# A change to a kernel

A Trainium2 kernel in raw Bass. Each change is traced through the code before it is run; then its result is given, and at the end why.

## The inputs

From the reference program:

~~~python
D_MODEL = 1024
BATCH = 1
SEQ = 256
DEPTH = 2
GRID_W = 64
CTX_LEN = 256
D_MIX = D_MODEL
F_GROUPS = 4
F_GROUP_DIM = 64
F_WIDTH = F_GROUPS * F_GROUP_DIM
MLA_HEADS = 8
QK_NOPE_DIM = 64
QK_ROPE_DIM = 32
V_HEAD_DIM = 64
MLA_WIDTH = MLA_HEADS * V_HEAD_DIM
Q_LORA_RANK = 256
KV_LORA_RANK = 128
CONV_WIDTH = D_MIX - F_WIDTH - MLA_WIDTH
CONV_KERNEL = 31
D_IN = F_WIDTH + Q_LORA_RANK + KV_LORA_RANK + QK_ROPE_DIM + 2 * CONV_WIDTH
SPLITS = (F_WIDTH,
          F_WIDTH + Q_LORA_RANK,
          F_WIDTH + Q_LORA_RANK + KV_LORA_RANK,
          F_WIDTH + Q_LORA_RANK + KV_LORA_RANK + QK_ROPE_DIM)
D_FF = 4 * D_MODEL
N_MOD = 6
ROPE_BASE = 10000.0
ROPE_AXIS_DIM = QK_ROPE_DIM // 2
ATTN_SCALE = (QK_NOPE_DIM + QK_ROPE_DIM) ** -0.5
Q_BLOCK = 128
EPS = 1e-6
DEPTH_2 = 1
N_BRANCH = 3
MIX_W = D_MODEL // 2
RWKV_HEAD = 64
RWKV_HEADS = MIX_W // RWKV_HEAD
RWKV_DECAY_RANK = 64
RWKV_A_RANK = 64
RWKV_G_RANK = 128
RWKV_GN_EPS = RWKV_HEAD * 1e-5
S5_GROUP = 16
def setup_inputs(seed=0):
    out = dict(first_inputs(seed))
    for name, value in second_inputs(seed + 1).items():
        if name != "x":
            out[name + "_2"] = value
    return out
def setup_inputs(seed=0):
    import zlib
    import numpy as np
    out = dict(_drawn_inputs(seed))
    spreads = {}
    factors = {'norm1_g': 3.886,
     'q_norm_g': 8.0,
     'kv_norm_g': 8.0,
     'b_dw': 8.0,
     'conv_ln_g': 4.95,
     'conv_ln_b': 8.0,
     'norm_mix_2': 3.165,
     'rw_w_up_2': 2.75,
     'rw_a0_2': 5.663,
     'rw_k_k_2': 64.0,
     'rw_k_a_2': 7.025,
     'rw_ln_w_2': 37.313,
     'rw_ln_b_2': 41.993,
     's5_a_re_2': 64.0,
     's5_a_im_2': 38.024,
     's5_b_re_2': 52.368,
     's5_b_im_2': 54.104,
     's5_c_re_2': 54.04,
     's5_c_im_2': 52.2,
     's5_log_step_2': 42.744,
     's5_b_glu_2': 64.0,
     'gla_norm_2': 7.646,
     'norm_mem_2': 8.0,
     'norm_xattn_2': 8.0,
     'norm_ffn_2': 17.091,
     'ffn_conv_b_2': 17.455,
     'norm_final_2': 7.968}
    for name, (base, spread) in spreads.items():
        noise = np.random.default_rng([zlib.crc32(name.encode()), seed]).standard_normal(out[name].shape)
        drawn = base * np.exp(spread * noise) if base else spread * noise
        out[name] = __import__('jax').numpy.asarray(drawn.astype(out[name].dtype))
    for name, factor in factors.items():
        out[name] = (out[name] * factor).astype(out[name].dtype)
    return out
~~~

## The kernel

This version passes the check below. Parts that the changes do not touch are left out, as marked.

~~~python
from contextlib import ExitStack
import numpy as np
import concourse.bass as bass
from concourse import mybir
F32 = mybir.dt.float32
ALU = mybir.AluOpType
ACT = mybir.ActivationFunctionType
AX = mybir.AxisListType.X
P = 128
T = 256
D = 1024
KD = D // P
LAYERS = 2
N_MOD = 6 * KD
HEADS, NOPE, ROPE, DV = 8, 64, 32, 64
# ... lines 16 to 25 left out
DFF = 4 * D
ATTN_SCALE = float(NOPE + ROPE) ** -0.5
MIX = 512
RH, RD = 8, 64
CHUNK = 64
NCH = T // CHUNK
# ... lines 32 to 38 left out
TILES_PER_CHUNK = 16
MOD_BLOCKS = N_MOD // 4
MOD_FIRST = 2 * KD // 4
# ... lines 42 to 46 left out
TAPS_EARLY = 46
# ... lines 48 to 57 stand in the diff
        for n in range(cols // P):
            for k in range(rows // P):
                out.append(((name, layer, n, k), array, layer, [(r0 + k * P, P, c0 + n * P, P)]))
    def z_tile(l, n, k):
# ... lines 62 to 69 left out
            return [(k * P, P, F_COLS + (n - 4) * P, P)]
# ... lines 71 to 76 stand in the diff
        for k in range(KD):
# ... lines 78 to 81 left out
    for l in range(LAYERS):
# ... lines 83 to 105 left out
        for n in range(WO_EARLY):
            for k in range(6):
                out.append((("wo", l, n, k), "w_o", l, [(k * P, P, n * P, P)]))
        gemm("pw2", "w_pw2", l, DC, DC)
# ... lines 110 to 117 stand in the diff
        out.append((("gkd", 0, 0, k), "w_in_2", 0, [(k * P, P, GLA0 + 1024, 16)]))
# ... lines 119 to 164 left out
for _n, _l, _c in VECTORS:
# ... lines 166 to 177 stand in the diff
    t["ones"] = np.ones((P, P))
# ... lines 179 to 184 left out
    norm = 1.0 / np.sqrt(T * 64)
    t["cn"] = (np.cos(ang) * norm).reshape(2, P, T).transpose(1, 0, 2).reshape(P, 2 * T)
    t["sn"] = (-np.sin(ang) * norm).reshape(2, P, T).transpose(1, 0, 2).reshape(P, 2 * T)
    pos = np.arange(T)
# ... lines 189 to 191 left out
    rope[64:96, :T] = 1.0
# ... lines 193 to 199 stand in the diff
    t["m_dt"] = (r < c) & (c // 16 == r // 16)
# ... lines 201 to 207 left out
    return np.concatenate([t[n] for n, _ in TABLES], 1).astype(np.float32)
def two_blocks(nc, weights, vectors, table_in, x_in, ctx_in, mem_in, c_in, s5b_in, s5c_in, out):
    stream = weight_stream()
    at = {key: i for i, (key, _, _, _) in enumerate(stream)}
    n_chunks = len(stream) // TILES_PER_CHUNK
    with ExitStack() as ctx:
        def sb(name, shape, dt=F32):
            return ctx.enter_context(nc.sbuf_tensor(name, shape, dt))
        def sem(name):
            return ctx.enter_context(nc.semaphore(name))
        xT = sb("xT", [P, KD, 2 * T])
        hT = sb("hT", [P, KD, 2 * T])
        ring = sb("ring", [P, SLOTS, TILES_PER_CHUNK, P])
        arena = sb("arena", [P, 16, 4 * T])
        aux = sb("aux", [P, 7, 4 * T])
        spare = sb("spare", [P, 4, 4 * T])
        tab = sb("tab", [P, NTAB])
        vec = sb("vec", [P, NCOL])
        modc = sb("modc", [P, LAYERS, N_MOD, 2])
        gain = sb("gain", [P, 2 * LAYERS, KD, 2])
# ... lines 228 to 234 left out
        def table(name):
            a, b = TAB[name]
            return tab[:, a:b]
# ... lines 238 to 242 left out
        flat = arena[:, :, :].rearrange("p a b -> p (a b)")
        hid = flat.rearrange("p (n t) -> p n t", n=DFF // P)
# ... lines 245 to 258 left out
        auxf = aux[:, :, :].rearrange("p a b -> p (a b)")
        sq = auxf[:, 0:4096].rearrange("p (n t) -> p n t", n=8)
# ... lines 261 to 263 left out
        fyT = auxf[:, 5632:6656].rearrange("p (n t) -> p n t", n=2)
# ... lines 265 to 273 stand in the diff
            return spare[:, i, :].rearrange("p (n t) -> p n t", t=T)
        xs = slice(T, 2 * T)
# ... lines 276 to 280 left out
        g_log, g_b = page(7)[:, 0:2, :], page(7)[:, 2:4, :]
# ... lines 282 to 287 left out
        s5b = spare[:, 0, :].rearrange("p (r n c) -> p r n c", r=2, n=S5T)
        s5bb = spare[:, 1, :].rearrange("p (r n c) -> p r n c", r=2, n=S5T)
        s5bt = spare[:, 2, :].rearrange("p (r g m) -> p r g m", r=2, g=4)
        s5c = spare[:, 3, :].rearrange("p (r n c) -> p r n c", r=2, n=S5T)
# ... lines 292 to 296 left out
        r_r, r_k, r_v, r_wg, r_lw, r_a, r_g, r_kk, r_b, r_e, r_at, r_kh, r_rt, r_a2, r_k2, r_bon = [page(i) for i in range(16)]
# ... lines 298 to 321 left out
        landed = [sem(f"slot{s}_landed") for s in range(SLOTS)]
        chunks_used = sem("chunks_used")
        names = ("small_loaded", "x_loaded", "stored", "act_order", "dve_order", "pool_order")
        names += ("silu_c", "squares", "h_ready", "ctx_scaled", "h_ctx_ready", "lora_squares", "cq_ready", "ckv_ready", "kr_turned", "kr_spread",
                  "q_nope", "max_ready", "prob_ready", "sum_ready", "conv_scaled", "conv_done", "conv_centred", "conv_act", "hidden",
# ... lines 327 to 333 stand in the diff
            b, n = plan[key]
            eng.wait_ge(bank_full[b], n)
        def taken(eng, key):
            b, n = plan[key]
            eng.wait_ge(bank_free[b], n)
        def bank(key):
            return ps[:, plan[key][0], :]
        def signaller(eng, order):
            count = {}
            def did(ins, name=None, key=None, wait=True):
                s = bank_free[plan[key][0]] if key is not None else S[name or order]
                at_key = ("bank", plan[key][0]) if key is not None else (name or order)
                ins.then_inc(s, 1)
                if wait:
                    if key is not None:
                        eng.wait_ge(s, plan[key][1])
                    else:
                        count[at_key] = count.get(at_key, 0) + 1
                        eng.wait_ge(s, count[at_key])
                elif key is None:
                    count[at_key] = count.get(at_key, 0) + 1
                return ins
            return did
        def side(l):
            return slice(0, 2 * T) if l == 0 else slice(T, 2 * T)
        def sides(l):
            return (0, 1) if l == 0 else (1,)
# ... lines 361 to 370 left out
        kept_turns = nc.dram_tensor("kept_turns", (P, 4, 2, 4 * T), F32).ap()
# ... lines 372 to 374 left out
        def _(pe):
# ... lines 376 to 379 left out
            def open_bank(key, pool="run"):
                b = pools[pool][turn[pool] % len(pools[pool])]
                turn[pool] += 1
                if uses[b]:
                    pe.wait_ge(bank_free[b], uses[b])
                uses[b] += 1
                plan[key] = (b, uses[b])
                return ps[:, b, :]
            def weight(key, wide=1):
                i = at[key]
                c, j = divmod(i, TILES_PER_CHUNK)
                while state["chunk"] < c:
                    if state["chunk"] >= 0:
                        state["owed"] += 1
                    state["chunk"] += 1
                    n = state["chunk"]
                    pe.wait_ge(landed[n % SLOTS], 16 * (n // SLOTS + 1))
                assert state["chunk"] == c
                if wide > 1:
                    assert j + wide <= TILES_PER_CHUNK
                    return ring[:, c % SLOTS, j:j + wide, :].rearrange("p a b -> p (a b)")
                return ring[:, c % SLOTS, j, :]
            def mm(o_, lhsT, rhs, start=True, stop=True, done=None):
                ins = nc.tensor.matmul(o_, lhsT, rhs, start=start, stop=stop, skip_group_check=True)
                if done is not None:
                    ins.then_inc(bank_full[plan[done][0]], 1)
                elif state["owed"]:
                    ins.then_inc(chunks_used, state["owed"])
                    state["owed"] = 0
            def gemm(name, l, n, K, rhs, o_, key, m=P, ready=None):
                for k in range(K):
                    if ready is not None:
                        ready(k)
                    w = weight((name, l, n, k))
                    mm(o_, w[:, 0:m], rhs(k), k == 0, k == K - 1, key if k == K - 1 else None)
# ... lines 415 to 439 left out
            def norm_stat_step(key, norm, k, s, K=KD):
                if k == 0:
                    open_bank(key, "hold")
                pe.wait_ge(S["squares"], KD * norm + k + 1)
                mm(bank(key)[:, s], ones, sq[:, k, s], k == 0, k == K - 1, key if k == K - 1 else None)
# ... lines 445 to 452 left out
            for l in range(LAYERS):
                s = side(l)
                for i, n in enumerate(Z_ORDER):
                    key = ("z", l, n)
                    sz = slice(0, 2 * T) if n in (2, 3) else s
# ... lines 458 to 464 stand in the diff
                    if l == 0:
# ... lines 466 to 574 left out
                for n in range(2):
                    key = ("pw2", l, n)
                    o_ = open_bank(key)
                    gemm("pw2", l, n, 2, lambda k: cact[:, k, s], o_[:, s], key,
                         ready=lambda k: pe.wait_ge(S["conv_act"], 2 * l + k + 1))
                for n in range(2):
                    taken(pe, ("pw2", l, n))
                for n in range(KD + 2):
                    if n < KD:
# ... lines 584 to 586 left out
                        for k in range(6 if early else 0, KD):
# ... lines 588 to 616 stand in the diff
            def hs(k):
# ... lines 618 to 778 left out
            def product(name, lhs, rhs, needs=()):
                for half in range(2):
                    for nd in needs:
                        taken(pe, (nd, half))
                    blocks((name, half), lhs, rhs, (2 * half, 2 * half + 1))
# ... lines 784 to 924 left out
        def _(act):
# ... lines 926 to 929 left out
            def squares(k, s, src_ready=None):
                if src_ready is not None:
                    taken(act, src_ready)
                did(f(sq[:, k, s], xT[:, k, s], ACT.Square), "squares", wait=False)
# ... lines 934 to 941 left out
            def table_of(func):
                did(f(warm[:, 0:1], eps6, func))
            root(("st", 0), rinv, slice(0, 2 * T), 1.0 / D)
            def mod_rows_out(l, q):
                key = ("modp", l, q)
                finished(act, key)
                did(f(mod_rows[:, q % 2, :], bank(key), ACT.Copy), key=key, wait=False)
            for q in range(MOD_FIRST):
                mod_rows_out(0, q)
            def modulated(norm, l, g, which, s_list):
                for k in range(KD):
                    act.wait_ge(S["scaled"], KD * norm + k + 1)
                    if k == 0:
                        act.wait_ge(S["gains"], norm + 1)
                    for sd in s_list:
# ... lines 957 to 962 stand in the diff
                    root(("st", 2), rinv, slice(0, 2 * T), 1.0 / D)
                if l == 0:
                    modulated(0, 0, 0, 0, (0, 1))
                else:
                    modulated(2, 1, 2, 0, (1,))
                    for k in range(KD):
                        act.wait_ge(S["ctx_scaled"], k + 1)
                        did(f(hT[:, k, 0:T], hT[:, k, 0:T], ACT.Identity, bias=modc[:, 1, k, 0:1], scale=gain[:, 2, k, 0:1]),
                            "h_ctx_ready", wait=False)
# ... lines 972 to 1039 left out
                for k in range(2):
                    act.wait_ge(S["conv_scaled"], 2 * l + k + 1)
                    did(f(cact[:, k, s], conv[:, k, s], ACT.Silu, bias=col("conv_ln_b", l, k),
                          scale=col("conv_ln_g", l, k)), "conv_act")
# ... lines 1044 to 1046 left out
                table_of(ACT.Sqrt)
# ... lines 1048 to 1081 stand in the diff
            def flat2(pg, half):
                return pg[:, 2 * half:2 * half + 2, :].rearrange("p a t -> p (a t)")
            def copied(key, dst, func=ACT.Copy, n=T, m=P, wait=False, **kw):
                finished(act, key)
                did(f(dst, bank(key)[0:m, 0:n], func, **kw), key=key, wait=wait)
# ... lines 1087 to 1168 left out
            def product(name, dst):
                for half in range(2):
                    copied((name, half), flat2(dst, half), n=512)
# ... lines 1172 to 1240 left out
        def _(pool):
            did = signaller(pool, "pool_order")
            for l in range(LAYERS):
# ... lines 1244 to 1247 left out
                for t in range(len(todo)):
                    nk = key_tiles(todo[t][2]) * P
# ... lines 1250 to 1263 stand in the diff
                        S[f"s5_back{g % 2}"], 16)
            for i in range(2):
                pool.wait_ge(S[f"s5_spilled{i}"], 32)
# ... lines 1267 to 1296 left out
        def _(dve):
# ... lines 1298 to 1310 left out
            def scaled(norm, s, key, name="scaled"):
                taken(dve, key)
                did(v.reciprocal(rinv[:, s], rinv[:, s]))
                for k in range(KD):
                    did(v.tensor_tensor(hT[:, k, s], xT[:, k, s], rinv[:, s], ALU.mult), name, wait=False)
# ... lines 1316 to 1322 stand in the diff
                did(ts(q[2], q[2], 1.0 / (2 * np.pi), None, ALU.mult))
# ... lines 1324 to 1342 left out
                did(tt(q[12], q[9], ar, ALU.mult))
# ... lines 1344 to 1379 stand in the diff
            for l in range(LAYERS):
# ... lines 1381 to 1460 left out
                taken(dve, ("cvar", l))
# ... lines 1462 to 1469 stand in the diff
                            ss = slice(sd * T, (sd + 1) * T)
                            ins = v.scalar_tensor_tensor(xT[:, n, ss], bank(key)[:, ss],
                                                         modc[:, l, gate + n, sd:sd + 1], xT[:, n, ss], ALU.mult, ALU.add)
                            did(ins, key=key if sd == 1 else None, wait=False)
                residual("wo", 2 * KD)
# ... lines 1475 to 1483 stand in the diff
                return pg[:, 2 * half:2 * half + 2, :].rearrange("p a t -> p (a t)")
# ... lines 1485 to 1491 left out
            for k in range(KD):
                did(stt(hT[:, k, xs], xT[:, k, xs], both[:, k:k + 1], rinv2[:, 0:T], ALU.mult, ALU.mult), "h2_ready", wait=False)
# ... lines 1494 to 1517 left out
            did(stt(g_tmp[:, :, :], g_log[:, :, :], -1.0, g_log[:, :, :], ALU.mult, ALU.max), "gla_dve")
# ... lines 1519 to 1526 stand in the diff
# ... lines 1527 to 1610 left out
            for n in range(4):
                did(stt(r_bon[:, n, :], r_r[:, n, :], col("rw_r_k_2", 0, n), r_k[:, n, :], ALU.mult, ALU.mult),
# ... lines 1613 to 1620 stand in the diff
                recip(flat2(r_e, half))
# ... lines 1622 to 1752 left out
            for k in range(KD):
                did(stt(xT[:, k, xs], xT[:, k, xs], col("norm_final_2", 0, k), rinv[:, xs], ALU.mult, ALU.mult), "result",
                    wait=False)
        @block.sync
# ... lines 1757 to 1763 stand in the diff
            for c in range(n_first):
                sp.dma_start(ring[:, c, :, :], weights[c, :, :, :]).then_inc(landed[c], 16)
            with sp.Fori(1, n_chunks // SLOTS) as i:
                for c in range(SLOTS):
                    sp.wait_ge(chunks_used, i * SLOTS + (c - SLOTS + 1))
                    sp.dma_start(ring[:, c, :, :], weights[i * SLOTS + c, :, :, :]).then_inc(landed[c], 16)
            sp.wait_ge(S["result"], KD)
            sp.dma_start(out, xT[:, :, T:2 * T]).then_inc(S["stored"], 16)
            sp.wait_ge(S["stored"], 16)
# ... lines 1773 to 1776 left out
    for key, array, layer, pieces in weight_stream():
# ... lines 1778 to 1784 left out
        parts, width = [], 0
# ... lines 1786 to 1823 left out
    for name, order in (("s5_b_re_2", (0, 1, 2)), ("s5_b_im_2", (0, 1, 2)), ("s5_c_re_2", (0, 2, 1)), ("s5_c_im_2", (0, 2, 1))):
# ... lines 1825 to 1833 left out
    out = nc.dram_tensor("result", (P, KD, T), F32, kind="ExternalOutput").ap()
# ... lines 1835 to 1839 left out
~~~

## The check

Each version is built for the chip and then run in the instruction-level simulator with its race detector on. The run must end, and the outputs must be finite and agree with the reference within bounds. A version can fail by a data race, a semaphore race, a deadlock, NaN or inf, wrong values, a read of memory that it has not written, or a refusal by the build. The simulator fills memory that was never written with NaN and refuses most reads of bytes that still belong to an earlier tile. The race detector takes semaphore waits and drains, with what follows from them, as order. Queue order serves between TensorE's matmuls and transposes, except in the row-tile case below; on another engine it does not order a compute instruction's write after an earlier compute instruction's read, whatever the distance. It also counts as data races, when nothing orders them, two engines on one PSUM bank and 32-partition quadrant, reads included; two matmuls from different row tiles of one tiling mode into one bank and quadrant; and two Pool instructions in which different Q7 cores both read or both write the same 16 partitions, the cores being counted from each operand's start partition. A wait on an engine's compute instruction covers its earlier compute instructions. Most reads of SBUF or PSUM bytes last written under another tensor's name are refused, padding included.

## Change 1, to the kernel above

~~~diff
--- before.py
+++ after.py
@@ -48,10 +48,24 @@
 BRANCH_ORDER = [(n, b) for n in range(3) for b in (1, 2)] + [(n, 0) for n in range(3)]
 BRANCH_ORDER += [(n, b) for n in range(3, D // 128) for b in (1, 2, 0)]
 LAG = 3
-SLOTS = 5
+SLOTS = 4
 ROUND = 12582912.0
 TWO_PI = 6.2831850
 DECAY = float(np.exp(-0.5))
+PAIRS1 = DFF // P // 2
+PAIRS2 = KD // 2
+PRODUCTS = (("a11", "b11"), ("a12", "b21"), ("s4", "b22"), ("s1", "t1"), ("s3", "t3"), ("s2", "t2"), ("a22", "t4"))
+PLACE = {"p1": 0, "p2": 1, "p3": 2, "p5": 3, "p7": 4, "p6": 5, "p4": 6}
+ROLES = {"a11": 0, "a12": 1, "s1": 2, "a22": 3}
+SUMS = {"s2": 0, "s3": 1, "s4": 2}
+def mlp_order(l):
+    halves = 2 if l == 0 else 1
+    per = PAIRS1 // halves
+    out = []
+    for hf in range(halves):
+        out += [("m1", hf, p, 0, 1) for p in range(hf * per, hf * per + per)]
+        out += [("m2", hf, p, g, per // 4) for p in range(PAIRS2) for g in range(per // 4)]
+    return out
 def weight_stream():
     out = []
     def gemm(name, array, layer, rows, cols, n_tiles=None, r0=0, c0=0):
@@ -71,6 +85,9 @@
         return [(k * P, P, A_COLS + (n - 6) * P, P)]
     def aligned():
         while len(out) % 4:
+            out.append((("pad", len(out)), None, 0, []))
+    def whole():
+        while len(out) % TILES_PER_CHUNK:
             out.append((("pad", len(out)), None, 0, []))
     def mod(l, q):
         aligned()
@@ -110,8 +127,16 @@
         for n in range(KD):
             for k in range(6 if n < WO_EARLY else 0, KD):
                 out.append((("wo", l, n, k), "w_o", l, [(k * P, P, n * P, P)]))
-        gemm("mlp1", "w_mlp1", l, D, DFF)
-        gemm("mlp2", "w_mlp2", l, DFF, D)
+        whole()
+        for what, hf, p, g, n in mlp_order(l):
+            for role in range(4):
+                for j in range(4):
+                    c = 2 * p + role // 2
+                    if what == "m1":
+                        r, array = j + 4 * (role % 2), "w_mlp1"
+                    else:
+                        r, array = 2 * (4 * (n * hf + g) + j) + role % 2, "w_mlp2"
+                    out.append(((what, l, hf, p, g, role, j), array, l, [(r * P, P, c * P, P)]))
     gemm("glain", "w_in_2", 0, D, 1024, c0=GLA0)
     gemm("glago", "w_in_2", 0, D, MIX, c0=GLA0 + 1024 + 16)
     for k in range(KD):
@@ -166,12 +191,13 @@
     COL[_n, _l or 0] = NCOL
     NCOL += _c
 TABLES = [("ident", P), ("ones", P), ("headones", P), ("dft", 2 * P), ("cn", 2 * T), ("sn", 2 * T), ("rope", 2 * T),
-          ("scan", 4 * T), ("eye", 64), ("m_d", 64), ("m_dt", 64), ("m_o", 64), ("m_lt", 64), ("m_le", 64),
-          ("pos", T), ("pick", 2), ("quarter", 1), ("eps6", 1), ("eps12", 1), ("epsgn", 1), ("eps5", 1)]
+          ("scan", T), ("eye", 64), ("m_d", 64), ("m_dt", 64), ("m_o", 64), ("m_lt", 64), ("m_le", 64),
+          ("pick", 2), ("quarter", 1), ("eps6", 1), ("eps12", 1), ("epsgn", 1), ("eps5", 1), ("pos", T)]
 TAB, NTAB = {}, 0
 for _n, _c in TABLES:
     TAB[_n] = (NTAB, NTAB + _c)
     NTAB += _c
+NTAB -= T
 def tables():
     t = {}
     t["ident"] = np.eye(P)
@@ -193,7 +219,7 @@
     rope[64:96, T:] = np.concatenate([np.cos(ang), np.cos(ang)], 0)
     rope[96:128, T:] = np.concatenate([-np.sin(ang), np.sin(ang)], 0)
     t["rope"] = rope
-    t["scan"] = np.broadcast_to((np.arange(4 * T) % CHUNK != 0).astype(float), (P, 4 * T))
+    t["scan"] = np.broadcast_to((np.arange(T) % CHUNK != 0).astype(float), (P, T))
     r, c = (np.arange(P) % 64)[:, None], np.arange(64)[None, :]
     t["eye"] = (r == c)
     t["m_d"] = (c < r) & (c // 16 == r // 16)
@@ -265,9 +291,45 @@
         mod_rows = fyT
         roped = auxf[:, 6656:7168]
         small2 = sb("small2", [P, 20, 16])
+        sums = sb("sums", [P, 2, 3, 512])
         pend = sb("pend", [P, 4, NCH])
         gend = sb("gend", [P, 2, NCH])
         raw = sb("raw", [P, 2, T + 1])
+        rawf = raw[:, :, :].rearrange("p a t -> p (a t)")
+        quads = [(l,) + step for l in range(LAYERS) for step in mlp_order(l)]
+        quad_chunk = [at[(what, l, hf, p, g, 0, 0)] // TILES_PER_CHUNK for l, what, hf, p, g, _ in quads]
+        quad_first = {(l, hf, what, p, g): n for n, (l, what, hf, p, g, _) in enumerate(quads)}
+        def width(l):
+            return T if l == 0 else T // 2
+        def half_a(l):
+            return slice(0, T) if l == 0 else slice(T, T + P)
+        def half_b(l):
+            return slice(T, 2 * T) if l == 0 else slice(T + P, 2 * T)
+        def h_form(l, f):
+            if l == 0:
+                return spare[:, f, :].rearrange("p (j t) -> p j t", t=T)
+            return hT[:, 2 * f:2 * f + 2, 0:T].rearrange("p a (b t) -> p a b t", t=P)
+        def h_form_tile(l, f, j):
+            if l == 0:
+                return spare[:, f, j * T:(j + 1) * T]
+            return hT[:, 2 * f + j // 2, (j % 2) * P:(j % 2) * P + P]
+        def h_quarter(l, i, tokens):
+            a = hT[:, 4 * i:4 * i + 4, tokens]
+            return a if l == 0 else a.rearrange("p (a b) t -> p a b t", b=2)
+        def hid_tile(l, n):
+            w = 2 * width(l)
+            return flat[:, n * w:(n + 1) * w]
+        def hid_form(l, f, kp):
+            w = width(l)
+            o_ = 8 * T * 2 * 2 + (4 * kp + f) * w
+            return flat[:, o_:o_ + w]
+        def scratch(l, i):
+            w = width(l)
+            if l == 0:
+                return auxf[:, 4096 + i * w:4096 + (i + 1) * w]
+            if i < 4:
+                return rawf[:, i * w:(i + 1) * w]
+            return auxf[:, 6144 + (i - 4) * w:6144 + (i - 3) * w]
         def page(i):
             return arena[:, i, :].rearrange("p (n t) -> p n t", t=T)
         def spage(i):
@@ -327,7 +389,7 @@
                   "x1_square", "x1_root", "h2_ready", "s5_loaded", "mem_loaded", "mem_squares", "mem_ready", "mem_kept", "mem_back", "scaled",
                   "gla_dve", "gla_act", "gla_done", "s5_act", "s5_dve", "s5_turn", "s5_tabs", "s5_scanned", "s5_states", "s5_states_v", "s5_spilled0", "s5_spilled1", "s5_back0", "s5_back1",
                   "s5_gelu", "y_s5_ready", "rw_shifted", "rw_squash", "rw_dve", "rw_act", "y_rw_ready", "merged",
-                  "xmax", "xprob", "fconv", "fsilu", "fgate", "gains", "conv_first", "result")
+                  "pos_loaded", "h_half", "h_forms", "quad_sums", "first_product", "hid_forms", "x_next", "xmax", "xprob", "fconv", "fsilu", "fgate", "gains", "conv_first", "result")
         S = {n: sem(n) for n in names}
         plan = {}
         def finished(eng, key):
@@ -458,7 +520,7 @@
                     o_ = open_bank(key)
                     def ready(k, i=i, n=n, l=l):
                         if i == 0:
-                            pe.wait_ge(S["h_ready"], KD * 2 * l + k + 1)
+                            pe.wait_ge(S["h_ready"], KD * l + k + 1)
                         if n == 2 and l == 1:
                             pe.wait_ge(S["h_ctx_ready"], k + 1)
                     gemm("z", l, n, KD, lambda k: hT[:, k, sz], o_[:, sz], key, ready=ready)
@@ -588,29 +650,64 @@
                             mm(o_[:, s], weight(("wo", l, n, k)), hT[:, k, s], k == 0, k == KD - 1, key if k == KD - 1 else None)
                     if n >= 2:
                         norm_stat_step(("st", 2 * l + 1), 2 * l + 1, n - 2, s)
-                for n in range(DFF // P):
-                    key = ("m1", l, n)
-                    o_ = open_bank(key)
-                    def ready(k, n=n, l=l):
+                per = PAIRS1 // (2 if l == 0 else 1)
+                last_half = 1 if l == 0 else 0
+                def h_act(form, j, first, l=l):
+                    if form == "b11":
+                        if first:
+                            pe.wait_ge(S["h_half"], (16 if l else 0) + j + 1)
+                        return hT[:, j, half_a(l)]
+                    if form in ("b21", "b22"):
+                        if first:
+                            pe.wait_ge(S["h_half"], (16 if l else 0) + (8 if form == "b22" and l == 0 else 4) + j + 1)
+                        return hT[:, 4 + j, half_a(l) if form == "b21" else half_b(l)]
+                    f = ("t1", "t3", "t2", "t4").index(form)
+                    if first and j == 0:
+                        pe.wait_ge(S["h_forms"], 4 * l + f + 1)
+                    return h_form_tile(l, f, j)
+                def hid_act(form, kp, hf, first, l=l):
+                    w = width(l)
+                    done = PAIRS1 * l + per * hf + kp + 1
+                    if form in ("b11", "b21", "b22"):
+                        if first and form == "b11":
+                            pe.wait_ge(S["hidden"], done)
+                        o_ = hid_tile(l, 2 * kp + (form != "b11"))
+                        return o_[:, w:2 * w] if form == "b22" else o_[:, 0:w]
+                    if first and form == "t1":
+                        pe.wait_ge(S["hid_forms"], done)
+                    return hid_form(l, ("t1", "t3", "t2", "t4").index(form), kp)
+                def stat_of_x(n, l=l):
+                    if l == 0:
+                        norm_stat_step(("st", 2), 2, n, slice(0, 2 * T))
+                    else:
                         if n == 0:
-                            pe.wait_ge(S["h_ready"], KD * (2 * l + 1) + k + 1)
-                    gemm("mlp1", l, n, KD, lambda k: hT[:, k, s], o_[:, s], key, ready=ready)
-                for n in range(KD + 2):
-                    if n < KD:
-                        key = ("m2", l, n)
-                        o_ = open_bank(key)
-                        def ready(k, n=n, l=l):
-                            if n == 0:
-                                pe.wait_ge(S["hidden"], DFF // P * l + k + 1)
-                        gemm("mlp2", l, n, DFF // P, lambda k: hid[:, k, s], o_[:, s], key, ready=ready)
-                    if n >= 2 and l == 0:
-                        norm_stat_step(("st", 2), 2, n - 2, slice(0, 2 * T))
-                    if n >= 2 and l == 1:
-                        k = n - 2
-                        if k == 0:
                             open_bank(("st", 4), "hold")
-                        pe.wait_ge(S["squares"], KD * 4 + 2 * k + 2)
-                        mm(bank(("st", 4)), ones, sq[:, k, :], k == 0, k == KD - 1, ("st", 4) if k == KD - 1 else None)
+                        pe.wait_ge(S["squares"], KD * 4 + 2 * n + 2)
+                        mm(bank(("st", 4)), ones, sq[:, n, :], n == 0, n == KD - 1, ("st", 4) if n == KD - 1 else None)
+                for what, hf, p, g, groups in mlp_order(l):
+                    n_quad = quad_first[l, hf, what, p, g]
+                    w = width(l)
+                    for i, (wf, af) in enumerate(PRODUCTS):
+                        b, o = divmod(i * w, 512)
+                        key = (what, l, hf, p, b)
+                        if g == 0 and o == 0:
+                            open_bank(key)
+                        closes = g == groups - 1 and (o + w == 512 or i == 6)
+                        for j in range(4):
+                            rhs = h_act(af, j, hf == 0 and p == 0) if what == "m1" else hid_act(af, 4 * g + j, hf, p == 0)
+                            if wf in ROLES:
+                                lhsT = weight((what, l, hf, p, g, ROLES[wf], j))
+                            else:
+                                lhsT = sums[:, n_quad % 2, SUMS[wf], j * P:(j + 1) * P]
+                            if i == 2 and j == 0:
+                                pe.wait_ge(S["quad_sums"], n_quad + 1)
+                            mm(bank(key)[:, o:o + w], lhsT, rhs, g == 0 and o == 0 and j == 0, g == groups - 1 and j == 3,
+                               key if closes and j == 3 else None)
+                    if what == "m2" and hf == last_half and g == 0 and p:
+                        stat_of_x(2 * p - 2)
+                        stat_of_x(2 * p - 1)
+                stat_of_x(KD - 2)
+                stat_of_x(KD - 1)
             pools["run"].append(7)
             gate_list = iter([("gateA", n, n) for n in range(14)] + [("gateB", n, 14 + n) for n in range(4)]
                              + [("gateC", n, 18 + n) for n in range(6)])
@@ -957,6 +1054,20 @@
                         o_ = hT[:, k, sd * T:(sd + 1) * T]
                         did(f(o_, o_, ACT.Identity, bias=modc[:, l, which + k, sd:sd + 1], scale=gain[:, g, k, sd:sd + 1]),
                             "h_ready" if sd == 1 else None, wait=False)
+            def modulated_halves(l):
+                norm = 2 * l + 1
+                act.wait_ge(S["gains"], norm + 1)
+                order = [(k, 0) for k in range(KD)] + [(k, 1) for k in (4, 5, 6, 7, 0, 1, 2, 3)] if l == 0 else [(k, 1) for k in range(KD)]
+                for k, sd in order:
+                    act.wait_ge(S["scaled"], KD * norm + k + 1)
+                    o_ = hT[:, k, sd * T:(sd + 1) * T]
+                    did(f(o_, o_, ACT.Identity, bias=modc[:, l, 3 * KD + k, sd:sd + 1], scale=gain[:, norm, k, sd:sd + 1]),
+                        "h_half", wait=False)
+            def first_product(l, what, hf, p):
+                key = (what, l, hf, p, 0)
+                finished(act, key)
+                w = width(l)
+                did(f(scratch(l, 3), bank(key)[:, 0:w], ACT.Copy), "first_product", wait=False)
             for l in range(LAYERS):
                 s = side(l)
                 if l == 1:
@@ -1048,34 +1159,53 @@
                 for n in range(KD):
                     squares(n, s, ("wo", l, n))
                 root(("st", 2 * l + 1), rinv, s, 1.0 / D)
-                modulated(2 * l + 1, l, 2 * l + 1, 3 * KD, sides(l))
-                if l == LAYERS - 1:
+                modulated_halves(l)
+                if l == 0:
                     did(f(small2[:, 0, :], cols("s5_log_step_2", 0, S5T), ACT.Exp), "s5_act")
                     act.wait_ge(S["s5_dve"], 1)
                     did(f(small2[:, 1, :], small2[:, 13, :], ACT.Exp))
                     act.wait_ge(S["s5_dve"], 2)
                     did(f(small2[:, 5, :], small2[:, 4, :], ACT.Sin, scale=TWO_PI))
                     did(f(small2[:, 7, :], small2[:, 6, :], ACT.Sin, scale=TWO_PI, bias=table("quarter")), "s5_act")
-                for n in range(DFF // P):
-                    finished(act, ("m1", l, n))
-                    did(f(hid[:, n, s], bank(("m1", l, n))[:, s], ACT.Relu), key=("m1", l, n), wait=False)
-                    if l == LAYERS - 1 and n % 6 == 5 and n // 6 < 4:
-                        g = n // 6
-                        act.wait_ge(S["s5_turn"], g + 1)
-                        if g >= 2:
-                            act.wait_ge(S[f"s5_spilled{g % 2}"], 16)
-                        did(f(aux[:, 3 + 2 * (g % 2), :], aux[:, 0, :], ACT.Sin, scale=TWO_PI))
-                        did(f(aux[:, 2 + 2 * (g % 2), :], aux[:, 1, :], ACT.Sin, scale=TWO_PI, bias=table("quarter")), "s5_tabs")
-                        act.dma_start(kept_turns[:, g, :, :], aux[:, 2 + 2 * (g % 2):4 + 2 * (g % 2), :]).then_inc(
-                            S[f"s5_spilled{g % 2}"], 16)
-                if l == LAYERS - 1:
-                    for i in range(2):
-                        act.wait_ge(S[f"s5_spilled{i}"], 32)
-                table_of(ACT.Sqrt)
-                for n in range(KD):
-                    squares(n, slice(0, 2 * T) if l == 0 else s, ("m2", l, n))
+                last_bank = 3 if l == 0 else 1
+                def relu_squared(hf, p, l=l):
+                    q = p - hf * (PAIRS1 // 2)
+                    two = flat[:, q * 4 * width(l):(q + 1) * 4 * width(l)]
+                    did(f(two, two, ACT.Relu))
+                    did(f(two, two, ACT.Square), "hidden", wait=False)
+                def squares_of_x(n, l=l):
+                    act.wait_ge(S["x_next"], 2 * KD * l + (KD if l == 0 else 0) + n + 1)
+                    squares(n, slice(0, 2 * T) if l == 0 else side(l))
                     if l == 1:
                         did(f(sq[:, n, 0:T], xT[:, n, xs], ACT.Square, scale=col("final_norm_g", 0, n)), "squares", wait=False)
+                before = None
+                for what, hf, p, g, groups in mlp_order(l):
+                    if g < groups - 1:
+                        continue
+                    if before is not None:
+                        taken(act, (before[0], l, before[1], before[2], last_bank))
+                    if before is not None and before[0] == "m1":
+                        relu_squared(*before[1:])
+                    if l == 0 and what == "m2" and hf == 0:
+                        act.wait_ge(S["s5_turn"], p + 1)
+                        if p:
+                            act.wait_ge(S[f"s5_spilled{(p - 1) % 2}"], 16 * ((p - 1) // 2 + 1))
+                        did(f(aux[:, 3, :], aux[:, 0, :], ACT.Sin, scale=TWO_PI))
+                        did(f(aux[:, 2, :], aux[:, 1, :], ACT.Sin, scale=TWO_PI, bias=table("quarter")), "s5_tabs")
+                        act.dma_start(kept_turns[:, p, :, :], aux[:, 2:4, :]).then_inc(S[f"s5_spilled{p % 2}"], 16)
+                    first_product(l, what, hf, p)
+                    if before is not None and before[0] == "m2" and hf == (1 if l == 0 else 0) and what == "m2":
+                        squares_of_x(2 * p - 2)
+                        squares_of_x(2 * p - 1)
+                    if l == 0 and what == "m2" and hf == 1 and p == 0:
+                        for i in range(2):
+                            act.wait_ge(S[f"s5_spilled{i}"], 32)
+                        table_of(ACT.Sqrt)
+                    if l == 1 and what == "m2" and p == 0:
+                        table_of(ACT.Sqrt)
+                    before = (what, hf, p)
+                squares_of_x(KD - 2)
+                squares_of_x(KD - 1)
             def rooted(key, dst, scale, eps, n=2 * T):
                 finished(act, key)
                 did(f(dst, bank(key)[:, 0:n], ACT.Sqrt, bias=table(eps), scale=scale), key=key)
@@ -1250,14 +1380,25 @@
                     pool.wait_ge(S["sum_ready"], len(steps(0)) * l + t + 1)
                     did(nc.gpsimd.tensor_scalar(prob[:, t % 4, 0:nk], prob[:, t % 4, 0:nk], small[:, 3, t:t + 1], None,
                                                 ALU.mult), "prob_ready", wait=False)
+                if l == 0:
+                    finished(pool, ("pv", 0, HEADS // 2 - 1))
+                    pool.dma_start(auxf[:, 6656:6656 + T], table_in[:, NTAB:NTAB + T]).then_inc(S["pos_loaded"], 16)
                 if l == LAYERS - 1:
                     finished(pool, ("pv", 1, HEADS // 2 - 1))
                     pool.dma_start(spare[:, 0, :], s5b_in).then_inc(S["s5_loaded"], 16)
                     pool.dma_start(spare[:, 3, :], s5c_in).then_inc(S["s5_loaded"], 16)
-                for n in range(DFF // P):
-                    taken(pool, ("m1", l, n))
-                    did(nc.gpsimd.tensor_tensor(hid[:, n, s], hid[:, n, s], hid[:, n, s], ALU.mult), "hidden", wait=False)
-            finished(pool, ("m2", 1, KD - 1))
+                per = PAIRS1 // (2 if l == 0 else 1)
+                for p in range(PAIRS1):
+                    w, kp = width(l), p % per
+                    pool.wait_ge(S["hidden"], PAIRS1 * l + p + 1)
+                    b11, b12 = hid_tile(l, 2 * kp)[:, 0:w], hid_tile(l, 2 * kp)[:, w:2 * w]
+                    b21, b22 = hid_tile(l, 2 * kp + 1)[:, 0:w], hid_tile(l, 2 * kp + 1)[:, w:2 * w]
+                    t1, t3, t2, t4 = (hid_form(l, f, kp) for f in range(4))
+                    did(nc.gpsimd.tensor_tensor(t1, b12, b11, ALU.subtract))
+                    did(nc.gpsimd.tensor_tensor(t3, b22, b12, ALU.subtract), wait=False)
+                    did(nc.gpsimd.tensor_tensor(t2, b22, t1, ALU.subtract))
+                    did(nc.gpsimd.tensor_tensor(t4, b21, t2, ALU.subtract), "hid_forms", wait=False)
+            finished(pool, ("m2", 1, 0, PAIRS2 - 1, 1))
             def turns_back(g):
                 for i in range(2):
                     pool.dma_start(s5_cs[g % 2][i], kept_turns[:, g, i, :].rearrange("p (n t) -> p n t", t=T)).then_inc(
@@ -1316,7 +1457,7 @@
             q = [small2[:, i, :] for i in range(20)]
             ar, ai = cols("s5_a_re_2", 0, S5T), cols("s5_a_im_2", 0, S5T)
             tt, ts, stt = v.tensor_tensor, v.tensor_scalar, v.scalar_tensor_tensor
-            def s5_parameters():
+            def s5_numbers():
                 dve.wait_ge(S["s5_act"], 1)
                 did(tt(q[2], q[0], ai, ALU.mult))
                 did(tt(q[13], q[0], ar, ALU.mult), "s5_dve")
@@ -1344,36 +1485,41 @@
                 did(tt(q[14], q[8], ai, ALU.mult))
                 did(tt(q[12], q[12], q[14], ALU.subtract))
                 did(tt(q[12], q[12], q[10], ALU.mult))
-                def turns(g):
-                    if g:
-                        dve.wait_ge(S["s5_tabs"], g)
-                    pos = table("pos").unsqueeze(1).to_broadcast([P, 4, T])
-                    hi = q[15][:, 4 * g:4 * g + 4].unsqueeze(2).to_broadcast([P, 4, T])
-                    lo = q[16][:, 4 * g:4 * g + 4].unsqueeze(2).to_broadcast([P, 4, T])
-                    a, r = (aux[:, i, :].rearrange("p (n t) -> p n t", t=T) for i in range(2))
-                    did(tt(a, pos, hi, ALU.mult))
-                    did(ts(r, a, ROUND, -ROUND, ALU.add, ALU.add))
-                    did(tt(a, a, r, ALU.subtract))
-                    did(tt(r, pos, lo, ALU.mult))
-                    did(tt(a, a, r, ALU.add))
-                    did(ts(r, a, ROUND, -ROUND, ALU.add, ALU.add))
-                    did(tt(a, a, r, ALU.subtract))
-                    did(stt(r, a, -1.0, a, ALU.mult, ALU.min), "s5_turn")
-                for g in range(4):
-                    turns(g)
-                dve.wait_ge(S["s5_loaded"], 32)
-                w_re, w_im = aux[:, 6, 0:512], aux[:, 6, 512:1024]
+            def turns(g):
+                if g:
+                    dve.wait_ge(S["s5_tabs"], g)
+                else:
+                    dve.wait_ge(S["pos_loaded"], 16)
+                pos = auxf[:, 6656:6656 + T].unsqueeze(1).to_broadcast([P, 4, T])
+                hi = q[15][:, 4 * g:4 * g + 4].unsqueeze(2).to_broadcast([P, 4, T])
+                lo = q[16][:, 4 * g:4 * g + 4].unsqueeze(2).to_broadcast([P, 4, T])
+                a, r = (aux[:, i, :].rearrange("p (n t) -> p n t", t=T) for i in range(2))
+                did(tt(a, pos, hi, ALU.mult))
+                did(ts(r, a, ROUND, -ROUND, ALU.add, ALU.add))
+                did(tt(a, a, r, ALU.subtract))
+                did(tt(r, pos, lo, ALU.mult))
+                did(tt(a, a, r, ALU.add))
+                did(ts(r, a, ROUND, -ROUND, ALU.add, ALU.add))
+                did(tt(a, a, r, ALU.subtract))
+                did(stt(r, a, -1.0, a, ALU.mult, ALU.min), "s5_turn")
+            def s5_inputs(part):
+                w_re, w_im = aux[:, 5, 0:512], aux[:, 5, 512:1024]
                 w_re = w_re.rearrange("p (n c) -> p n c", n=S5T)
                 w_im = w_im.rearrange("p (n c) -> p n c", n=S5T)
                 f_re = q[11].unsqueeze(2).to_broadcast([P, S5T, 32])
                 f_im = q[12].unsqueeze(2).to_broadcast([P, S5T, 32])
-                did(tt(w_re, s5b[:, 0, :, :], f_re, ALU.mult))
-                did(tt(w_im, s5b[:, 1, :, :], f_im, ALU.mult))
-                did(tt(s5bb[:, 0, :, :], w_re, w_im, ALU.subtract))
-                did(tt(w_re, s5b[:, 1, :, :], f_re, ALU.mult))
-                did(tt(w_im, s5b[:, 0, :, :], f_im, ALU.mult))
-                did(tt(s5bb[:, 1, :, :], w_re, w_im, ALU.add), "s5_dve")
-                did(ts(s5c[:, 1, :, :], s5c[:, 1, :, :], -1.0, None, ALU.mult), "s5_dve")
+                if part == 0:
+                    dve.wait_ge(S["s5_loaded"], 32)
+                    did(tt(w_re, s5b[:, 0, :, :], f_re, ALU.mult))
+                    did(tt(w_im, s5b[:, 1, :, :], f_im, ALU.mult))
+                    did(tt(s5bb[:, 0, :, :], w_re, w_im, ALU.subtract))
+                elif part == 1:
+                    did(tt(w_re, s5b[:, 1, :, :], f_re, ALU.mult))
+                    did(tt(w_im, s5b[:, 0, :, :], f_im, ALU.mult))
+                    did(tt(s5bb[:, 1, :, :], w_re, w_im, ALU.add), "s5_dve")
+                else:
+                    did(ts(s5c[:, 1, :, :], s5c[:, 1, :, :], -1.0, None, ALU.mult), "s5_dve")
+            quad_done = [0]
             did(v.memset(cs[:, :, 2:32], 0.0), "silu_c")
             scaled(0, slice(0, 2 * T), ("st", 0))
             mods(0, 0, 0, 4 * MOD_FIRST)
@@ -1462,8 +1608,58 @@
                 did(v.reciprocal(rinv2[:, s], rinv2[:, s]))
                 for k in range(2):
                     did(v.tensor_tensor(conv[:, k, s], conv[:, k, s], rinv2[:, s], ALU.mult), "conv_scaled")
+                def weight_sums(n):
+                    c, b = quad_chunk[n], n % 2
+                    dve.wait_ge(landed[c % SLOTS], 16 * (c // SLOTS + 1))
+                    if n >= 2:
+                        dve.wait_ge(chunks_used, quad_chunk[n - 2] + 1)
+                    a11, a12, a21, a22 = (ring[:, c % SLOTS, 4 * i:4 * i + 4, :].rearrange("p a b -> p (a b)") for i in range(4))
+                    s2, s3, s4 = (sums[:, b, i, :] for i in range(3))
+                    did(tt(s3, a11, a21, ALU.subtract))
+                    did(tt(a21, a21, a22, ALU.add))
+                    did(tt(s2, a21, a11, ALU.subtract))
+                    did(tt(s4, a12, s2, ALU.subtract), "quad_sums", wait=False)
+                def combined(l, what, hf, p):
+                    w = width(l)
+                    quad_done[0] += 1
+                    def product(name):
+                        b, o = divmod(PLACE[name] * w, 512)
+                        return bank((what, l, hf, p, b))[:, o:o + w]
+                    def of(name):
+                        return (what, l, hf, p, PLACE[name] * w // 512)
+                    if what == "m1":
+                        q = p - hf * (PAIRS1 // 2)
+                        c11, c12 = hid_tile(l, 2 * q)[:, 0:w], hid_tile(l, 2 * q)[:, w:2 * w]
+                        c21, c22 = hid_tile(l, 2 * q + 1)[:, 0:w], hid_tile(l, 2 * q + 1)[:, w:2 * w]
+                    else:
+                        c11, c12, c21, c22 = (scratch(l, 4 + i) for i in range(4))
+                    u2, u3, u4, p1 = (scratch(l, i) for i in range(4))
+                    dve.wait_ge(S["first_product"], quad_done[0])
+                    did(tt(c11, p1, product("p2"), ALU.add), key=of("p2") if l == 0 else None)
+                    finished(dve, of("p6"))
+                    did(tt(u2, p1, product("p6"), ALU.add))
+                    did(tt(u3, u2, product("p7"), ALU.add), key=of("p7") if l == 0 else None)
+                    did(tt(u4, u2, product("p5"), ALU.add))
+                    did(tt(c12, u4, product("p3"), ALU.add))
+                    did(tt(c22, u3, product("p5"), ALU.add), key=of("p5"))
+                    finished(dve, of("p4"))
+                    did(tt(c21, u3, product("p4"), ALU.add), key=of("p4"))
+                    if what == "m2":
+                        for i in range(2):
+                            n = 2 * p + i
+                            if l == 0:
+                                for sd in range(2):
+                                    ss = slice(sd * T, (sd + 1) * T)
+                                    did(stt(xT[:, n, ss], scratch(l, 4 + 2 * i + sd), modc[:, l, 5 * KD + n, sd:sd + 1], xT[:, n, ss],
+                                            ALU.mult, ALU.add), "x_next" if sd else None, wait=False)
+                            else:
+                                c_ = auxf[:, 6144 + 2 * i * w:6144 + 2 * (i + 1) * w]
+                                did(stt(xT[:, n, xs], c_, modc[:, l, 5 * KD + n, 1:2], xT[:, n, xs], ALU.mult, ALU.add), "x_next",
+                                    wait=False)
                 def residual(name, gate):
                     for n in range(KD):
+                        if n >= KD - 2:
+                            weight_sums(quad_first[l, 0, "m1", 0, 0] + n - (KD - 2))
                         key = (name, l, n)
                         finished(dve, key)
                         for sd in sides(l):
@@ -1475,9 +1671,27 @@
                 if l == 1:
                     gains(1, 4 * KD, "norm2_g", 3)
                 scaled(2 * l + 1, s, ("st", 2 * l + 1))
-                if l == LAYERS - 1:
-                    s5_parameters()
-                residual("m2", 5 * KD)
+                dve.wait_ge(S["h_half"], 16 if l == 0 else 16 + KD)
+                b11, b12 = h_quarter(l, 0, half_a(l)), h_quarter(l, 0, half_b(l))
+                b21, b22 = h_quarter(l, 1, half_a(l)), h_quarter(l, 1, half_b(l))
+                t1, t3, t2, t4 = (h_form(l, i) for i in range(4))
+                did(tt(t1, b12, b11, ALU.subtract), "h_forms")
+                did(tt(t3, b22, b12, ALU.subtract), "h_forms")
+                did(tt(t2, b22, t1, ALU.subtract), "h_forms")
+                did(tt(t4, b21, t2, ALU.subtract), "h_forms")
+                if l == 0:
+                    s5_numbers()
+                first = quad_first[l, 0, "m1", 0, 0]
+                end = first + len(mlp_order(l))
+                for n, (what, hf, p, g, groups) in enumerate(mlp_order(l), first):
+                    if g == groups - 1:
+                        combined(l, what, hf, p)
+                    if n + 2 < end:
+                        weight_sums(n + 2)
+                    if l == 0 and what == "m2" and hf == 0 and g == 0:
+                        turns(p)
+                    if l == 1 and what == "m2" and p == 0 and g < 3:
+                        s5_inputs(g)
             def recip(a):
                 did(v.reciprocal(a, a))
             def flat2(pg, half):
@@ -1519,8 +1733,9 @@
             did(ts(g_b[:, :, :], g_log[:, :, :], 0.0, None, ALU.min))
             dve.wait_ge(S["gla_act"], 1)
             did(tt(g_log[:, :, :], g_b[:, :, :], g_tmp[:, :, :], ALU.subtract))
-            did(v.tensor_tensor_scan(g_b[:, :, :].rearrange("p a t -> p (a t)"), table("scan")[:, 0:2 * T],
-                                     g_log[:, :, :].rearrange("p a t -> p (a t)"), 0.0, ALU.mult, ALU.add), "gla_dve")
+            for n in range(2):
+                did(v.tensor_tensor_scan(g_b[:, n, :], table("scan"), g_log[:, n, :], 0.0, ALU.mult, ALU.add),
+                    "gla_dve" if n else None)
             dve.wait_ge(S["gla_act"], 2)
             did(v.tensor_copy(gend[:, :, :], g_log[:, :, :].rearrange("p i (c t) -> p i c t", t=CHUNK)[:, :, :, CHUNK - 1]))
             for n in range(4):
@@ -1613,8 +1828,9 @@
                     "rw_dve" if n == 3 else None)
             for half in range(2):
                 finished(dve, ("kks", half))
-            did(v.tensor_tensor_scan(r_b[:, :, :].rearrange("p a t -> p (a t)"), table("scan"),
-                                     r_lw[:, :, :].rearrange("p a t -> p (a t)"), 0.0, ALU.mult, ALU.add), "rw_dve")
+            for n in range(4):
+                did(v.tensor_tensor_scan(r_b[:, n, :], table("scan"), r_lw[:, n, :], 0.0, ALU.mult, ALU.add),
+                    "rw_dve" if n == 3 else None)
             did(tt(r_a2[:, :, :], r_b[:, :, :], r_lw[:, :, :], ALU.subtract), "rw_dve")
             for half in range(2):
                 taken(dve, ("kks", half))
@@ -1757,7 +1973,7 @@
         def _(sp):
             sp.dma_start(xT[:, :, 0:T], ctx_in).then_inc(S["x_loaded"], 16)
             sp.dma_start(xT[:, :, T:2 * T], x_in).then_inc(S["x_loaded"], 16)
-            sp.dma_start(tab[:, :], table_in).then_inc(S["small_loaded"], 16)
+            sp.dma_start(tab[:, :], table_in[:, 0:NTAB]).then_inc(S["small_loaded"], 16)
             sp.dma_start(vec[:, :], vectors).then_inc(S["small_loaded"], 16)
             sp.dma_start(cs_raw[:, :, :], c_in).then_inc(S["small_loaded"], 16)
             n_first = min(SLOTS, n_chunks)
~~~

### Trace

1. The hunks in order.
- `SLOTS` 5 to 4; constants and `mlp_order` for a seven-product 2x2 MLP.
- `whole()` pads the stream; the MLP weights go in as 16-tile quads.
- `scan` shrinks to T columns; `pos` moves to the end, outside `tab`.
- `sums` is new; the form, hidden and scratch views lie in `arena`, `aux`, `spare`, `hT`, `raw`.
- Seven semaphores are added; the z wait on `h_ready` becomes `KD * l`.
- PE: new m1/m2 loops, with statistics inside them.
- ACT: `modulated_halves`, `first_product`, `relu_squared`, `squares_of_x`; S5 turns move to layer 0.
- Pool: `pos` load and hidden forms.
- DVE: `weight_sums`, `combined`, h forms, split S5 work, per-tile scans.
- SP loads only `NTAB` table columns.

2. Space per partition. `sums` adds 2·3·512·4 = 12288 B. One ring slot gives back 16·128·4 = 8192 B. `scan` gives back 3072 B and `pos` 1024 B. The net growth is 0.

3. Is the algebra right? The products are P1=a11b11, P2=a12b21, P3=s4b22, P5=s1t1, P7=s3t3, P6=s2t2 and P4=a22t4. `t4` is b21−t2, the negated usual form, and `c21` adds p4 to match. `PLACE` follows the order of `PRODUCTS`. In `weight_sums`, a21 becomes s1 in place, and `ROLES["s1"]` = 2 reads that position. The values agree.

4. Can `sums` or a ring slot be overwritten early? Quad n writes buffer n%2 after `chunks_used >= quad_chunk[n-2]+1`. That increment rides on the first matmul of the following chunk, after all of quad n−2. SP refills a slot only after PE has used it, and PE passed `quad_sums` before that. At the wo residual, DVE waits for chunks c and c+1 before n=6 and n=7. PE can finish wo 6 and 7 without those evacuations, given free banks, so chunk c−3 is released. No fault.

5. Accumulation flags and banks. In layer 0, w=256 gives two products per bank: banks 0 (p1,p2), 1 (p3,p5), 2 (p7,p6), 3 (p4). `start` is set only at g=0, o=0, j=0. The Trainium skill's PSUM page says `first_mm` clears the bits of the whole bank, so the second product's first write overwrites and later ones add. Each bank is freed once: p2, p7, p5, p4. In layer 1, the two banks are freed by p5 and p4. ACT reads p1 after the bank closes, and DVE follows `first_product`. Good.

6. Arena ranges. Layer 0 tiles fill 16·512 = 8192 floats, and forms run 8192..16384. Layer 1 gives 32·256 = 8192 and the same end. Half 1 overwrites half 0 only after PE has closed banks that follow m2 of half 0. The `h_half` counts are 16 for layer 0, with b22 at 8+j+1, and 24 after layer 1; both match the issue order.

7. S5 turns in layer 0. ACT at m2 half 0, pair p waits `s5_turn` p+1. DVE issues `turns(p)` at g=0, after `weight_sums(n+2)`, which needs only PE's first matmul of g=1. Nothing in half 0 makes PE wait for ACT between g=0 and g=1 beyond hidden tiles already produced. Spill waits for p=1,2,3 are spilled0≥16, spilled1≥16, spilled0≥32. This closes.

8. Statistics in m2 half 1 of layer 0. Does the order on PE agree with the order on ACT? PE has, after each quad:
`if what == "m2" and hf == last_half and g == 0 and p: stat_of_x(2 * p - 2)`.
For layer 0, `per` is 8, so groups = 8//4 = 2. The first trip that meets this is p=1, g=0, not the pair's last group. `stat_of_x(0)` calls `norm_stat_step(("st", 2), 2, 0, ...)`, which waits `S["squares"] >= 8*2+0+1` = 17.

9. Who raises `squares` to 17? Norms 0 and 1 give 8 each, so 16. The next is `squares_of_x(0)` on ACT. ACT skips g=0 by `if g < groups - 1: continue`, and for p=1 runs in this order: `taken` on pair 0's bank 3, then `first_product(0, "m2", 1, 1)`, then `squares_of_x(0)` and `squares_of_x(1)`. `first_product` begins with `finished(act, key)`, key (m2,0,1,1,0).

10. When is that key finished? `closes = g == groups - 1 and (...)`, so bank 0 of pair 1 increments `bank_full` only in g=1, at i=1, j=3. `plan` holds the bank's current use count, and no earlier use can satisfy it. PE reaches g=1 only after passing the `squares` wait placed after g=0.

11. Could another path break the ring? `squares` is incremented through `squares`, plus a layer 1 extra that comes later. ACT's program is sequential, and the p=0 trip has `before` = m1, so it issues no squares of x. DVE supplies `x_next` for pair 0 and needs nothing more. The cycle is PE (waits squares 17, before g=1) and ACT (waits g=1's close, before squares 17). Both waits are unconditional.

12. Remaining places. In layer 1, groups = 4, and PE after g=0 of p=1 waits 8·4+0+2 = 34 while ACT waits for g=3: the same shape, met later. The `scan` splits restart every 64 columns, so they equal the old scans, and their semaphore counts are unchanged. The declared width of `table_in` and other uses of `raw` are in left-out lines and do not enter the verdict.

13. Weighing. Sums, banks, forms and turns close before this point. The circular wait in layer 0, m2 half 1, pair 1 occurs on every schedule, and no possible race found ranks above it. The forecast is a run that never ends.

Verdict before the run: it deadlocks (chance of passing: 3 in 100).

### Result

The version deadlocked.

~~~text
DeadlockException: Deadlock detected!
simulate(): machine quiescent with 49 timeline(s) still parked — deadlock:
  core 0 I-10601: parked on SemWait { wait: SyncWait { sync_type: semaphore, id: 120, ant_name: Some("chunks_used"), wait_mode: sem_ge_imm, wait_value: Some(86), wait_reg: None }, receive_overhead_ns: 7 }
  core 0 I-13256: parked on SemWait { wait: SyncWait { sync_type: semaphore, id: 120, ant_name: Some("chunks_used"), wait_mode: sem_ge_reg, wait_value: None, wait_reg: Some("SP_tmp_13205") }, receive_overhead_ns: 0 }
  core 0 I-2152: parked on SemWait { wait: SyncWait { sync_type: semaphore, id: 128, ant_name: Some("squares"), wait_mode: sem_ge_imm, wait_value: Some(17), wait_reg: None }, receive_overhead_ns: 29 }
[cut]
~~~

## Trying a fix

Steps 8 to 11 found this fault: `squares` 17 in I-2152 is PE's statistics wait. `chunks_used` 86 in I-10601, likely `weight_sums`, and SP's register wait in I-13256 only follow; the rest is cut. Moving the statistics past the closing group mends both layers.

~~~diff
--- before.py
+++ after.py
@@ -704,5 +704,5 @@
                             mm(bank(key)[:, o:o + w], lhsT, rhs, g == 0 and o == 0 and j == 0, g == groups - 1 and j == 3,
                                key if closes and j == 3 else None)
-                    if what == "m2" and hf == last_half and g == 0 and p:
+                    if what == "m2" and hf == last_half and g == groups - 1 and p:
                         stat_of_x(2 * p - 2)
                         stat_of_x(2 * p - 1)
~~~

PE now closes pair p before waiting for squares 2p-2 and 2p-1, so `first_product` can finish and ACT reaches `squares_of_x`. Their `x_next` comes from `combined` of pair p-1, which needs nothing later. Counts, accumulation order and space stay the same. The next chunk release waits for these squares, without a cycle. The remaining risk is a fault later in the run, in `aux` reuse or layer 1, that the deadlock hid. Chance of passing: 73 in 100.

The patched version passed the check.

The patched version passed, which confirms the cycle and that the one changed condition ends it in both layers; it was not run on a chip. The patch cures the fault. PE now runs the previous pair's statistics matmuls after a pair's last group, and the rest of the change stays as it was. The check asked for no other edit.

## Why change 1 failed

The rule comes from the code: each engine's program waits in order, and here neither increment could come first. Before the change, each m2 gemm closed its own bank before the statistics two tiles back, so no m2 group stood open across that wait. A chip would hang too: the Trainium skill's page on hangs names an unsatisfiable set of semaphore waits as a cause. That was not run.

The trace in hindsight. The forecast before the run was right, and steps 8 to 11 decided it. Step 12's layer 1 case was not reached in the failing run; the patched version lacks it, since the changed condition serves both layers. Step 4's "given free banks" rests on pools in left-out lines, and step 12 left the width of `table_in` open. The patched version changes neither and passes in the simulator.

To carry over. When an accumulation is split into groups and side work that another engine feeds is interleaved between them, check that each wait placed after an early group is fed by work which that engine issues before it waits for the bank's last group.
